# A change to a kernel

A Trainium2 kernel in raw Bass. Each change is traced through the code before it is run; then its result is given, and at the end why.

## The inputs

From the reference program:

~~~python
D_MODEL = 2048
BATCH = 1
SEQ = 256
DEPTH = 2
D_MIX = D_MODEL
GROUP = D_MIX // 4
MLA_HEADS = 4
MLA_NOPE = 128
MLA_ROPE = 64
MLA_V = GROUP // MLA_HEADS
MLA_QK = MLA_NOPE + MLA_ROPE
Q_LORA = 512
KV_LORA = 256
ROPE_BASE = 10000.0
ATT_BLOCK = 128
SC_WIDTH = GROUP
SC_K = 3
CF_WIDTH = GROUP
CF_K = 31
RET_HEADS = 4
RET_DV = GROUP // RET_HEADS
RET_DK = RET_DV // 2
RET_CHUNK = 128
D_FF = 5632
FFN_K = 3
PLE_DIM = 256
EPS = 1e-6
IN_SIZES = (Q_LORA, KV_LORA, MLA_ROPE,
            SC_WIDTH, SC_WIDTH, SC_WIDTH,
            CF_WIDTH, CF_WIDTH,
            RET_HEADS * RET_DK, RET_HEADS * RET_DK,
            RET_HEADS * RET_DV, RET_HEADS * RET_DV)
N_IN = sum(IN_SIZES)
F32 = jnp.float32
D_MIX_2 = D_MODEL
N_GROUPS = 4
GROUP_W = D_MIX_2 // N_GROUPS
HEAD_DIM = 128
N_HEADS = GROUP_W // HEAD_DIM
DIFF_QK_DIM = HEAD_DIM // 2
MOBA_BLOCK = 256
MOBA_TOPK = 3
MOBA_Q_CHUNK = 64
GLA_DK = HEAD_DIM // 2
GLA_DV = HEAD_DIM
GLA_RANK = 16
GLA_TAU = 16.0
Q_BLOCK = 128
def setup_inputs(seed=0):
    out = dict(first_inputs(seed))
    for name, value in second_inputs(seed + 1).items():
        if name != "x":
            out[name + "_2"] = value
    return out
def setup_inputs(seed=0):
    import zlib
    import numpy as np
    out = dict(_drawn_inputs(seed))
    spreads = {}
    factors = {'g_qa': 8.0,
     'g_kva': 8.0,
     'g_qn': 8.0,
     'g_kn': 8.0,
     'g_cf_ln': 5.729,
     'b_cf_ln': 6.252,
     'g_ret': 6.941,
     'g_ffn': 2.857,
     'g_pe': 8.0,
     'norm_g_2': 4.63,
     'fox_fb_2': 64.0,
     'diff_lam_2': 6.033,
     'diff_norm_g_2': 8.0,
     'gla_ba_2': 5.877,
     'gla_norm_g_2': 8.0,
     'final_norm_g_2': 7.635}
    for name, (base, spread) in spreads.items():
        noise = np.random.default_rng([zlib.crc32(name.encode()), seed]).standard_normal(out[name].shape)
        drawn = base * np.exp(spread * noise) if base else spread * noise
        out[name] = jnp.asarray(drawn.astype(out[name].dtype))
    for name, factor in factors.items():
        out[name] = (out[name] * factor).astype(out[name].dtype)
    return out
~~~

## The kernel

This version passes the check below. Parts that the changes do not touch are left out, as marked.

~~~python
from contextlib import ExitStack
import numpy as np
import concourse.bass as bass
from concourse import mybir
F32 = mybir.dt.float32
F32R = mybir.dt.float32r
I32 = mybir.dt.int32
ALU = mybir.AluOpType
ACT = mybir.ActivationFunctionType
AX = mybir.AxisListType.X
P = 128
T = 256
D = 2048
DC = D // P
L = 2
F = 5632
FC = F // P
NG = 4
GC = FC // NG
HEADS = 4
DVE_CF, POOL_CF = (0, 1), (2, 3)
EPS = 1e-6
RAW = 4
PI = float(np.pi)
LEVELS = (128, 64, 32, 16, 8, 4, 2, 1)
FINE = (16, 8, 4, 2, 1, 0)
A_ZQ, A_ZKV, A_ZKR, A_SCB, A_SCC, A_SCH, A_CFA, A_CFG, A_RQ, A_RK, A_RV, A_RG = (
    0, 512, 768, 832, 1344, 1856, 2368, 2880, 3392, 3648, 3904, 4416)
B_FQ, B_FF, B_FG, B_DQ, B_MQ, B_GQ, B_GA, B_GG = 0, 1536, 1540, 2052, 4100, 6148, 7172, 7188
def rotation(half, group):
    m = np.zeros((P, P), np.float32)
    for base in range(0, P, group):
        for i in range(half):
            m[base + half + i, base + i] = -1.0
            m[base + i, base + half + i] = 1.0
    return m
def rope_rows(rot, group):
    inv = (np.float32(500000.0) ** (-np.arange(0, rot, 2, dtype=np.float32) / np.float32(rot))).astype(np.float32)
    ang = (np.arange(T, dtype=np.float32)[:, None] * inv[None, :]).astype(np.float32)
    cos, sin = np.ones((P, T), np.float32), np.zeros((P, T), np.float32)
    for base in range(0, P, group):
        for i in range(rot):
            cos[base + i] = np.cos(ang[:, i % (rot // 2)].astype(np.float64))
            sin[base + i] = np.sin(ang[:, i % (rot // 2)].astype(np.float64))
    return cos, sin
def constant_blocks():
    k, q = np.arange(P)[:, None], np.arange(T)[None, :]
    blocks = {"ident": np.eye(P)}
    tri = np.where(np.arange(P)[None, :] <= np.arange(P)[:, None], 0.0, -1e30)
    blocks["causal"] = np.concatenate([tri, np.zeros((P, P)), tri], 1)
    blocks["rot_mla"] = rotation(32, 64)
    blocks["rot_diff"] = rotation(8, 64)
    blocks["rot_moba"] = rotation(16, 128)
    inv_mla = np.float32(10000.0) ** (-np.arange(0, 64, 2, dtype=np.float32) / np.float32(64))
    inv_ret = np.float32(1.0) / (np.float32(10000.0) ** np.linspace(0.0, 1.0, 32, dtype=np.float32))
    blocks["inv_freq"] = np.stack([inv_mla[np.arange(P) % 32], inv_ret[np.arange(P) % 32]], 1)
    for h in range(HEADS):
        lg = np.log(np.float32(1.0) - np.float32(2.0 ** (-5.0 - h)), dtype=np.float64)
        blocks[f"decay{h}"] = np.where(q >= k, np.exp(lg * np.maximum(q - k, 0)), 0.0) * 0.125
    s, t = np.arange(P)[:, None] % 32, np.arange(32)[None, :]
    fine = []
    for half in FINE:
        if half:
            m = (s // (2 * half) == t // (2 * half)) & (s % (2 * half) < half) & (t % (2 * half) >= half)
        else:
            m = s == t
        fine += [m * 0.125] * 2
    blocks["fine"] = np.concatenate(fine, 1)
    return {n: np.ascontiguousarray(b, dtype=np.float32) for n, b in blocks.items()}
CONST = constant_blocks()
CONST_AT, CONST_W = {}, 0
for _n, _b in CONST.items():
    CONST_AT[_n] = (CONST_W, _b.shape[1])
    CONST_W += _b.shape[1]
TABLES = np.concatenate(rope_rows(16, 64) + rope_rows(32, 128), 1)
for _k, _n in enumerate(("cos_diff", "sin_diff", "cos_moba", "sin_moba")):
    CONST_AT[_n] = (CONST_AT["decay0"][0] + _k * T, T)
VECTORS = (("g_mix", 16), ("g_qa", 4), ("g_kva", 2), ("g_qn", 2), ("g_kn", 2), ("w_sc", 12), ("w_cf", 124),
           ("b_cf", 4), ("g_cf_ln", 4), ("b_cf_ln", 4), ("g_ret", 4), ("g_ffn", 16), ("w_ffn_conv", 264),
           ("g_pe", 16), ("norm_g_2", 16), ("fox_fb_2", 1), ("diff_norm_g_2", 1), ("gla_ba_2", 2),
           ("gla_norm_g_2", 1), ("final_norm_g_2", 16))
class Run:
    def __init__(self, name, w, kt, m, count, col, src, k0=0, loop=False):
        self.name, self.w, self.kt, self.m, self.count, self.col = name, w, kt, m, count, col
        self.src, self.k0, self.loop, self.first = src, k0, loop, 0
def build(nc, d, out):
    with ExitStack() as ctx:
        _build(nc, d, out, ctx)
    return nc
def _build(nc, d, out, ctx):
    def sb(name, shape, dt=F32):
        return ctx.enter_context(nc.sbuf_tensor(name, shape, dt))
    x = sb("x", [P, DC, T])
    H = sb("H", [P, DC, 2 * T], F32R)
    raw = sb("raw", [P, RAW, 2048])
    whi = sb("whi", [P, 2, 2048], F32R)
    wlo = sb("wlo", [P, 2, 2048], F32R)
    cst = sb("cst", [P, CONST_W])
    cols = sb("cols", [P, 1024])
    ones = sb("ones", [P, P])
    eps = sb("eps", [P, 1])
    trig = sb("trig", [P, 4, T])
    neglam = sb("neglam", [P, L])
    lamv = sb("lamv", [P, 8])
    wa2 = trig[0:16, 0:L, :]
    pT_hl = sb("pT_hl", [P, L, 2, 2 * T], F32R)
    sqacc = sb("sqacc", [P, T])
    sqtmp = sb("sqtmp", [P, T])
    rms = sb("rms", [P, T])
    act_f = sqtmp
    rstd = sb("rstd", [P, 2 * T])
    tmp = sb("tmp", [P, 4, T])
    soft = sb("soft", [P, 2, 384])
    stat = sb("stat", [P, 16])
    counted = sb("unused", [P, 3])
    inv_rms = sb("inv_rms", [P, 4])
    probT = sb("probT", [P, 384])
    vtok = sb("vtok", [P, T])
    w4 = sb("w4", [P, 4, T])
    small = sb("small", [P, T])
    small2 = sb("small2", [P, T])
    area = nc.sbuf_tensor("z", [P, 32, T], F32)
    z = area.__enter__()
    area_y = nc.sbuf_tensor("y", [P, DC, T], F32)
    y = area_y.__enter__()
    area_y.__exit__(None, None, None)
    area_cq = nc.sbuf_tensor("cq", [P, 6, 2 * T], F32R)
    cq = area_cq.__enter__()
    area_cq.__exit__(None, None, None)
    area.__exit__(None, None, None)
    G = ctx.enter_context(nc.sbuf_tensor("G", [P, 2, GC, 2 * T], F32R))
    ctx.enter_context(nc.sbuf_tensor("rest_of_y", [P, 48 * T - 2 * GC * 2 * T], F32))
    bank = [ctx.enter_context(nc.psum_tensor(f"bank{b}", [P, 512], F32)) for b in range(4)]
    pS = ctx.enter_context(nc.psum_tensor("pS", [P, 512], F32))
    pT = ctx.enter_context(nc.psum_tensor("pT", [P, 512], F32))
    pO = ctx.enter_context(nc.psum_tensor("pO", [P, 512], F32))
    pX = ctx.enter_context(nc.psum_tensor("pX", [P, 512], F32))
    aux = [pS, pT, pO, pX]
    sems = {}
    def S(name):
        if name not in sems:
            sems[name] = ctx.enter_context(nc.semaphore(name))
        return sems[name]
    def C(name, a=0, b=None):
        at, w = CONST_AT[name]
        return cst[:, at + a:at + (w if b is None else b)]
# ... lines 147 to 153 left out
    def col(name, l, k=0):
        at = col_at[name, l] + k
        return cols[:, at:at + 1]
# ... lines 157 to 175 left out
    def straight(c0, step=P):
        return lambda i, j: c0 + (i * 4 + j) * step
    runs, by = [], {}
    def add(key, *a, **k):
        r = Run(key, *a, **k)
        r.first = sum(q.count for q in runs)
        runs.append(r)
        by[key] = r
# ... lines 184 to 215 left out
    def run_of(n):
        for r in runs:
            if r.first <= n < r.first + r.count:
                return r
        return None
    def groups(eng, r, tail):
        full = (r.count - tail) // 4 if r.loop else 0
        if full >= 2:
            with eng.Fori(0, full) as i:
                for j in range(4):
                    yield i, j
        else:
            full = 0
        for k in range(4 * full, r.count):
            yield k // 4, k % 4
    def at_run(r, i, j, ahead=0):
        return run_of(r.first + 4 * i + j + ahead) if isinstance(i, int) else r
    Y_ORDER = [[12, 13, 14, 15, 4, 5, 6, 7, 0, 1, 2, 3, 8, 9, 10, 11],
               [12, 13, 14, 15, 0, 1, 2, 3, 4, 5, 6, 7, 8, 9, 10, 11]]
    def zd(k):
        return z[:, (28 + k) % 32, :]
    def decay_at(v):
        return small2[:] if v % 2 == 0 else tmp[:, 2, :]
    def advance(beside, stages=2):
        for _ in range(stages if beside is not None else 0):
            next(beside, None)
    def finish(beside):
        for _ in beside:
            pass
    block = ctx.enter_context(nc.Block())
    @block.sync
    def _(sp):
        xs = d["x"][0].rearrange("(b t) f -> t b f", t=P)
        sp.dma_start(z[:, 0:16, :].rearrange("p (b c) t -> p b (c t)", b=2), xs).then_inc(S("x_in"), 16)
        for r in runs:
            for i, j in groups(sp, r, 0):
                n = r.first + j
                slot = n % RAW
                if not (isinstance(i, int) and n + 4 * i < RAW):
                    sp.wait_ge(S("lo_ready"), n + 4 * i - RAW + 1)
                src = r.w.rearrange("(k p) n -> p k n", p=P)[:, r.k0:r.k0 + r.kt, bass.ds(r.col(i, j), r.m)]
                sp.dma_start(raw[:, slot, 0:r.kt * r.m].rearrange("p (k m) -> p k m", m=r.m),
                             src).then_inc(S(f"raw{slot}"), 16)
        sp.wait_ge(S("out_stored"), 16 * 8)
    @block.gpsimd
    def _(pool):
        pool.memset(ones[:], 1.0).then_inc(S("pool_const"), 1)
        pool.memset(eps[:], EPS).then_inc(S("pool_const"), 1)
        for k, name in enumerate(("g_ready", "act_f32", "gate_silu")):
            pool.memset(counted[:, k:k + 1], 0.0).then_inc(S(name), 1)
        pool.memset(z[:, 16:20, :], 0.0).then_inc(S("stage_zero"), 1)
        done = {"sq": 0, "add": 0, "norm": 0, "g": 0, "tap": 0}
        def square_sum(final):
            if done["norm"]:
                pool.wait_ge(S("norm_sum"), done["norm"])
            done["norm"] += 1
            if done["g"]:
                pool.wait_ge(S("g_ready"), 1 + done["g"])
            if done["tap"]:
                pool.wait_ge(S("cf_pool"), done["tap"])
            for c in range(DC):
                pool.wait_ge(*final(c))
                if c > 1:
                    pool.wait_ge(S("pool_add"), done["add"])
                pool.tensor_tensor((sqtmp if c else sqacc)[:], x[:, c, :], x[:, c, :],
                                   ALU.mult).then_inc(S("pool_sq"), 1)
                done["sq"] += 1
                if c:
                    pool.wait_ge(S("pool_sq"), done["sq"])
                    ins = pool.tensor_tensor(sqacc[:], sqacc[:], sqtmp[:], ALU.add)
                    if c < DC - 1:
                        ins.then_inc(S("pool_add"), 1)
                        done["add"] += 1
                    else:
                        ins.then_inc(S("square_sum"), 1)
        def slab_of(key):
            return lambda c: (S("evac"), by[key].first + c + 1)
        def activations(l, g):
            r = by["up", l, g]
            base = (l * NG + g) * GC
            pool.wait_ge(S("square_sum"), done["norm"])
            for i, j in groups(pool, r, 2):
                if j % 2 == 0:
                    continue
# ... lines 300 to 328 left out
            square_sum(slab_of(("down", l, NG - 1)))
            square_sum(lambda c: (S("gated"), DC * l + c + 1))
        for l in range(L):
            for c in range(2):
                pair = 2 * l + c
                for v in range(len(LEVELS)):
                    pool.wait_ge(S("level_exp"), len(LEVELS) * pair + v + 1)
                    if pair or v > 1:
                        pool.wait_ge(S("level_done"), 9 * pair + max(v - 1, 0))
                    if pair and v == 0:
                        pool.wait_ge(S("gla_fine"), 2 * pair)
                    e = decay_at(v)
                    pool.tensor_tensor(w4[:, 2 * (v % 2), :], z[:, 2 + c, :], e, ALU.mult)
                    pool.tensor_tensor(w4[:, 2 * (v % 2) + 1, :], z[:, c, :], e, ALU.mult).then_inc(S("level_ready"), 1)
            square_sum(slab_of(("wout", l)))
    @block.tensor
    def _(pe):
        cnt = {}
        def nth(name):
            cnt[name] = cnt.get(name, 0) + 1
            return cnt[name]
        def run(key, operand=None, beside=None):
            r = by[key]
            for i, j in groups(pe, r, 0):
                n = r.first + j
                pe.wait_ge(S("lo_ready"), n + 4 * i + 1)
                if not (isinstance(i, int) and n + 4 * i < 4):
                    pe.wait_ge(S("evac"), n + 4 * i - 3)
                b = bank[n % 4]
                for k in range(r.kt):
                    if k == r.kt * 6 // 8:
                        advance(beside, 1)
                    if operand is not None and (isinstance(i, int) and i == 0 and j == 0 or r.loop and j == 0):
                        operand(k)
                    w = slice(k * r.m, (k + 1) * r.m)
                    o = b[0:r.m, 0:T]
                    pe.matmul(o, whi[:, n % 2, w], r.src[:, k, 0:T], start=k == 0, stop=False)
                    pe.matmul(o, whi[:, n % 2, w], r.src[:, k, T:2 * T], start=False, stop=False)
                    last = pe.matmul(o, wlo[:, n % 2, w], r.src[:, k, 0:T], start=False, stop=k == r.kt - 1)
                last.then_inc(S("slab_done"), 1)
                advance(beside, 1)
        def transposed(pieces):
            for rnd in range(0, len(pieces), 4):
                k = nth("setup_round")
                if k > 4:
                    pe.wait_ge(S("x_chunk"), k - 4)
                for q, piece in enumerate(pieces[rnd:rnd + 4]):
                    last = pe.transpose(aux[(k - 1) % 4][:, q * P:(q + 1) * P], piece, C("ident"))
                last.then_inc(S("setup_turn"), 1)
        def norm_sum():
            k = nth("norm")
            pe.wait_ge(S("square_sum"), k)
            pe.matmul(pX[:, 0:T], ones[:], sqacc[:], start=True, stop=True).then_inc(S("norm_sum"), 1)
        def norm_beside():
            yield
            norm_sum()
            yield
        def h_ready(base):
            return lambda c: pe.wait_ge(S("h_ready"), base + c + 1)
        def y_ready(base, block_):
            return lambda c: pe.wait_ge(S("h_ready"), base + Y_ORDER[block_].index(c) + 1)
        def sum_features(src, chunks, dst, wait, rows_=P):
            pe.wait_ge(*wait)
            for c in range(chunks):
                last = pe.matmul(dst, ones[0:rows_, :], src(c), start=c == 0, stop=c == chunks - 1)
            last.then_inc(S("feature_sum"), 1)
        def token_sums(srcs):
            for s, parts in enumerate(srcs):
                for t in range(2):
                    for m, (src, n) in enumerate(parts):
                        last = pe.matmul(pX[:, 2 * s + t:2 * s + t + 1], src[0:n, t * P:(t + 1) * P], ones[0:n, 0:1],
                                         start=m == 0, stop=m == len(parts) - 1, skip_group_check=True)
            last.then_inc(S("feature_sum"), 1)
        def spread(n):
            pe.wait_ge(S("inverted"), nth("spread"))
            for c in range(n):
                last = pe.matmul(pX[:, c * P:(c + 1) * P], inv_rms[:, c:c + 1].to_broadcast([P, P]), C("ident"),
                                 start=True, stop=True, skip_group_check=True)
            last.then_inc(S("spread"), 1)
        def head_sum():
            pe.wait_ge(S("head_sq"), nth("head_sq"))
            token_sums([[(small2, P)]])
        def scores(pairs, wait):
            k = nth("scores")
            pe.wait_ge(*wait)
            if k > 1:
                pe.wait_ge(S("masked"), k - 1)
            for a, b, q0, w in ((0, P, 0, P), (P, 3 * P, P, T)):
                for m, (q, kk) in enumerate(pairs):
                    last = pe.matmul(pS[:, a:b], q[:, q0:q0 + P], kk[:, 0:w], start=m == 0, stop=m == len(pairs) - 1)
            last.then_inc(S("scores"), 1)
        def turn_probs(unit):
            k = nth("turn")
            pe.wait_ge(S("probs"), k)
            for b in range(3):
                last = pe.transpose(pT[:, b * P:(b + 1) * P], soft[:, unit, b * P:(b + 1) * P], C("ident"))
            last.then_inc(S("probs_turned"), 1)
        def turn_v(v):
            k = nth("turn_v")
            if k > 1:
                pe.wait_ge(S("head_out"), k - 1)
            for b in range(2):
                last = pe.transpose(pO[:, T + b * P:T + (b + 1) * P], v[:, b * P:(b + 1) * P], C("ident"))
            last.then_inc(S("v_turned"), 1)
        def prob_v():
            k = nth("pv")
            pe.wait_ge(S("probT"), k)
            pe.wait_ge(S("vtok"), k)
            pe.matmul(pO[:, 0:T], vtok[:, 0:P], probT[:, 0:T], start=True, stop=False)
            pe.matmul(pO[:, P:T], vtok[:, P:T], probT[:, T:384], start=False, stop=True).then_inc(S("head_pv"), 1)
        def rotate(mats, wait):
            pe.wait_ge(*wait)
            for o, (lhs, src) in enumerate(mats):
                last = pe.matmul(pX[0:lhs.shape[1], o * T:(o + 1) * T], lhs, src, start=o == 0, stop=True,
                                 skip_group_check=True)
            last.then_inc(S("rotated"), 1)
        def free_rotate(lhs, src):
            k = nth("rope")
            if k > 1:
                pe.wait_ge(S("rope_done"), k - 1)
            pe.matmul(pX[:, 0:T], lhs, src, start=True, stop=True).then_inc(S("rotated"), 1)
        def heads(qkv, fox=None):
            def first(h):
                q, kk, _ = qkv[h]
                if fox is None:
                    scores([(q, kk)], (S("rope_done"), cnt["ropes"]))
                else:
                    fox_scores(h, q, kk, fox)
# ... lines 457 to 467 left out
        def fox_scores(h, q, kk, l):
            k = nth("scores")
            pe.wait_ge(S("fox_cum"), l + 1)
            if k > 1:
                pe.wait_ge(S("masked"), k - 1)
            pick = C("ident")[0:HEADS, h:h + 1].to_broadcast([HEADS, T])
            for a, b, q0, w in ((0, P, 0, P), (P, 3 * P, P, T)):
                pe.matmul(pS[:, a:b], q[:, q0:q0 + P], kk[:, 0:w], start=True, stop=False)
                pe.matmul(pS[:, a:b], w4[0:HEADS, 0, q0:q0 + P], pick[:, 0:w], start=False, stop=False)
                last = pe.matmul(pS[:, a:b], pick[:, q0:q0 + P], w4[0:HEADS, 1, 0:w], start=False, stop=True)
            last.then_inc(S("scores"), 1)
        def ret_heads(l):
# ... lines 480 to 486 left out
            for h in range(HEADS):
# ... lines 488 to 491 left out
                pe.wait_ge(S("rope_done"), cnt["rope"])
                pe.matmul(pT[:, 0:T], rk[:, 0:P], rq, start=True, stop=False, skip_group_check=True)
                pe.matmul(pT[:, T:384], rk[:, P:T], rq[:, P:T], start=False, stop=True,
                          skip_group_check=True).then_inc(S("ret_scores"), 1)
                yield
# ... lines 497 to 514 left out
            def sums():
                pe.wait_ge(S("mla_sq"), nth("mla"))
                token_sums([[(w4[:, 2 * m, :], P), (w4[:, 2 * m + 1, :], 64)] for m in range(2)])
# ... lines 518 to 539 left out
        def ropes(lhs, key, chunk):
            pe.wait_ge(S("head_out"), cnt["pv"])
            for c in range(8):
                pe.wait_ge(S("evac"), by[key].first + c + 1)
                free_rotate(lhs, z[:, (chunk + c) % 32, :])
                yield
            cnt["ropes"] = cnt["rope"]
# ... lines 547 to 596 left out
        def fox_heads(l):
            yield
            yield
            yield
            yield
            yield from heads([(z[:, 12 + h, :], z[:, 16 + h, :], z[:, 20 + h, :]) for h in range(HEADS)], l)
            yield from ropes(C("rot_diff"), ("diff", l), 28)
# ... lines 604 to 606 left out
            def first(h, s):
                q, kk = zd(h)[64 * s:64 * s + 64], zd(4 + h)[64 * s:64 * s + 64]
                scores([(q, kk)], (S("rope_done"), cnt["ropes"]))
# ... lines 610 to 682 left out
            finish(beside)
            beside = diff_heads(l)
            run(("moba", l), None, beside)
            finish(beside)
            finish(heads([(z[:, 12 + h, :], z[:, 16 + h, :], z[:, 20 + h, :]) for h in range(HEADS)]))
            hbase += DC
            run(("wout", l), y_ready(hbase, 1))
            hbase += DC
        norm_sum()
        for rnd in range(8):
            pe.wait_ge(S("final_chunk"), 2 * rnd + 2)
            b = bank[rnd % 4]
            if rnd >= 4:
                pe.wait_ge(S("final_evac"), rnd - 3)
            for q in range(2):
                for t in range(2):
                    last = pe.transpose(b[:, t * T + q * P:t * T + (q + 1) * P],
                                        z[:, 2 * rnd + q, t * P:(t + 1) * P], C("ident"))
            last.then_inc(S("final_turn"), 1)
    @block.scalar
    def _(act):
        cnt = {}
        def nth(name):
            cnt[name] = cnt.get(name, 0) + 1
            return cnt[name]
        def link(ins):
            k = nth("link")
            ins.then_inc(S("act_order"), 1)
            act.wait_ge(S("act_order"), k)
        def split_hi(r, i, j, ahead):
            rr = at_run(r, i, j, ahead)
            if rr is None:
                return
            n = r.first + j + ahead
            w = rr.kt * rr.m
            act.wait_ge(S(f"raw{n % RAW}"), 16 * (n // RAW + 1 + i))
            act.activation(whi[:, n % 2, 0:w], raw[:, n % RAW, 0:w], ACT.Copy).then_inc(S("hi_ready"), 1)
        def run(key, beside=None):
            r = by[key]
            for i, j in groups(act, r, 2):
                act.wait_ge(S("slab_done"), r.first + j + 4 * i + 1)
                split_hi(r, i, j, 2)
                yield i, j
                advance(beside)
        def root(dst, src, mean):
            act.activation(dst, src, ACT.Sqrt, scale=mean, bias=eps[:]).then_inc(S("root"), 1)
        def norm():
            act.wait_ge(S("norm_sum"), nth("norm"))
            act.activation(rms[:], pX[:, 0:T], ACT.Sqrt, scale=1.0 / D, bias=eps[:]).then_inc(S("rms"), 1)
        def h_hi(src, name, base):
            for c in range(DC):
                if name:
                    act.wait_ge(S(name), base + c + 1)
                act.activation(H[:, c, 0:T], src(c), ACT.Copy).then_inc(S("h_hi"), 1)
        def y_hi(block_, lo, hi):
            for c in Y_ORDER[block_][lo:hi]:
                act.activation(H[:, c, 0:T], y[:, c, :], ACT.Copy).then_inc(S("h_hi"), 1)
        def norm_h():
            k = nth("norm_h")
            norm()
            h_hi(lambda c: tmp[:, c % 4, :], "h_f32", DC * (k - 1))
        def x_hi(g, l, name, base):
            for c in range(DC):
                act.wait_ge(S(name), base + (c // 2 + 1 if name == "x_chunk" else c + 1))
                act.activation(H[:, c, 0:T], x[:, c, :], ACT.Copy, scale=col(g, l, c)).then_inc(S("h_hi"), 1)
        def exp_rows(unit):
            k = nth("exp")
            act.wait_ge(S("row_max"), k)
            for b, (lo, hi) in enumerate(((0, P), (P, 384))):
                last = act.activation(soft[:, unit, lo:hi], soft[:, unit, lo:hi], ACT.Exp,
                                      bias=stat[:, 4 * unit + b:4 * unit + b + 1],
                                      accum_out=stat[:, 4 * unit + 2 + b:4 * unit + 3 + b])
            last.then_inc(S("exp"), 1)
        def take_probs():
            k = nth("take")
            act.wait_ge(S("probs_turned"), k)
            if cnt["v"] > 1:
                act.wait_ge(S("head_pv"), cnt["v"] - 1)
            act.activation(probT[:], pT[:, 0:384], ACT.Copy).then_inc(S("probT"), 1)
        def take_v():
            k = nth("v")
            act.wait_ge(S("v_turned"), k)
            if k > 1:
                act.wait_ge(S("head_pv"), k - 1)
            act.activation(vtok[:], pO[:, T:2 * T], ACT.Copy).then_inc(S("vtok"), 1)
        def square_head():
            act.wait_ge(S("head_pv"), cnt["v"])
            act.activation(small2[:], pO[:, 0:T], ACT.Square).then_inc(S("head_sq"), 1)
        def root_head():
            act.wait_ge(S("feature_sum"), nth("fs"))
            root(rstd[:, 0:T], pX[:, 0:T], 1.0 / P)
        def root_tokens(columns, mean):
            act.wait_ge(S("feature_sum"), nth("fs"))
            if "spread" in cnt:
                act.wait_ge(S("spread"), cnt["spread"])
            nth("spread")
            root(inv_rms[:, 0:columns], pX[:, 0:columns], mean)
        def heads():
            exp_rows(0)
            yield
            for h in range(HEADS):
                take_v()
                if h + 1 < HEADS:
                    exp_rows((h + 1) % 2)
                yield
                take_probs()
                yield
                yield
        def gates(key, chunk, first=0, beside=None):
            for i, j in run(key, beside):
                k = 4 * i + j
                if k >= first:
                    act.wait_ge(S("evac"), by[key].first + k + 1)
                    act.activation(z[:, (chunk + k) % 32, :], z[:, (chunk + k) % 32, :],
                                   ACT.Silu).then_inc(S("gate"), 1)
        def ret_heads(l):
# ... lines 799 to 822 left out
            act.wait_ge(S("lora_f32"), 2 * (l + 1))
            act.activation(cq[:, :, 0:T], z[:, 0:6, :], ACT.Copy).then_inc(S("cq_hi"), 1)
            yield
        def mla_heads(l):
            def squares(h):
                if h:
                    act.wait_ge(S("mla_rope"), cnt["mla"])
                act.activation(w4[:, 0, :], z[:, h, :], ACT.Square)
                act.activation(w4[0:64, 1, :], z[0:64, 4 + h, :], ACT.Square)
                act.activation(w4[:, 2, :], z[:, 8 + 2 * h, :], ACT.Square)
                act.activation(w4[0:64, 3, :], small[0:64, :], ACT.Square).then_inc(S("mla_sq"), 1)
# ... lines 834 to 853 left out
        def gla_heads(l):
# ... lines 855 to 860 left out
            for c in range(2):
# ... lines 862 to 867 left out
                for e in range(2):
                    src, dst = (pS, pT)[e], soft[:, e, :]
                    act.activation(dst[:, P:T], src[:, P:T], ACT.Copy, scale=0.125)
                    for o in (0, T):
                        act.activation(dst[0:64, o + 64:o + P], src[0:64, o + 64:o + P], ACT.Copy, scale=0.125)
                        for row in (0, 64):
                            last = act.activation(dst[row:row + 32, o + row + 32:o + row + 64],
                                                  src[row:row + 32, o + row + 32:o + row + 64], ACT.Copy, scale=0.125)
                    last.then_inc(S("gla_coarse"), 1)
                yield
                for e in range(2):
                    act.wait_ge(S("gla_fine"), 2 * (2 * l + c + 1))
                    act.wait_ge(S("gla_coarse"), 2 * (2 * l + c) + e + 1)
                    act.wait_ge(S("head_pv"), cnt["v"])
                    act.activation(probT[:], soft[:, e, :], ACT.Copy).then_inc(S("probT"), 1)
                    take_v()
                    yield
# ... lines 885 to 888 left out
        def fox_heads(l):
            act.wait_ge(S("fox_x"), l + 1)
            f = w4[0:HEADS, :, :]
            link(act.activation(f[:, 2, :], small2[0:HEADS, :], ACT.Abs))
            link(act.activation(f[:, 2, :], f[:, 2, :], ACT.Exp, scale=-1.0))
            act.activation(f[:, 2, :], f[:, 2, :], ACT.Ln, bias=1.0).then_inc(S("fox_ln"), 1)
            yield
            yield
            yield from heads()
# ... lines 898 to 901 left out
                exp_rows(1)
                yield
                take_v()
                yield
                take_probs()
                yield
                square_head()
                yield
                root_tokens(2, 1.0 / P)
                if h + 1 < HEADS:
                    exp_rows(0)
                yield
            yield
        act.dma_start(cst[:], d["const"]).then_inc(S("const_in"), 16)
        act.wait_ge(S("stage_zero"), 1)
        zc = z[:, 16:20, :].rearrange("p a t -> p (a t)")
        for part, tile, v, w in vector_loads():
            act.dma_start(zc[part:part + v.shape[0], tile * P:tile * P + w], v).then_inc(S("vec_in"), 16)
        act.dma_start(z[:, 20:24, :].rearrange("p (l b) f -> p l b f", l=L)[:, 0],
                      d["p"][0, 0].rearrange("(b t) f -> t b f", t=P)).then_inc(S("p_in"), 16)
        act.dma_start(z[:, 20:24, :].rearrange("p (l b) f -> p l b f", l=L)[:, 1],
                      d["p"][1, 0].rearrange("(b t) f -> t b f", t=P)).then_inc(S("p_in"), 16)
        act.dma_start(z[:, 24:26, :].rearrange("p l t -> p (l t)"),
                      d["diff_lam_2"].rearrange("l a e -> (l a e)").partition_broadcast(P)).then_inc(S("small_in"), 16)
        act.dma_start(z[:, 26, :].bitcast(I32), d["positions"][0].partition_broadcast(P)).then_inc(S("small_in"), 16)
        for k in range(2):
            act.wait_ge(S("setup_turn"), 11 + k)
            act.activation(pT_hl[:, k, :, 0:T], aux[(10 + k) % 4][:, :].rearrange("p (c t) -> p c t", c=2),
                           ACT.Copy).then_inc(S("p_hi"), 1)
        act.wait_ge(S("angles"), 4)
        act.activation(trig[:], trig[:], ACT.Sin).then_inc(S("trig"), 1)
        act.wait_ge(S("lam_sums"), 4)
        act.activation(lamv[:, 4:8], lamv[:, 0:4], ACT.Exp).then_inc(S("lam_exp"), 1)
        r0 = runs[0]
        split_hi(r0, 0, 0, 0)
        split_hi(r0, 0, 1, 0)
        act.wait_ge(S("cols_ready"), 2)
        x_hi("g_mix", 0, "x_chunk", 0)
        norm()
        for l in range(L):
            gates(("ret", l), 16, 8)
            beside = ret_heads(l)
            for key in ("zq", "zkr", "cfg", "cfa"):
                for i, j in run((key, l), beside):
                    if key == "cfg":
                        act.wait_ge(S("evac"), by["cfg", l].first + 4 * i + j + 1)
                        act.activation(z[:, 8 + 4 * i + j, :], z[:, 8 + 4 * i + j, :],
                                       ACT.Sigmoid).then_inc(S("cf_gate"), 1)
            finish(beside)
            for key in ("qn", "qr", "kv"):
                for _ in run((key, l)):
                    pass
            beside = mla_heads(l)
            for _ in run(("sc", l), beside):
                pass
            finish(beside)
            act.wait_ge(S("feature_sum"), nth("fs"))
            act.wait_ge(S("cf_centred"), 4 * (l + 1))
            act.activation(z[:, 20:24, :], z[:, 16:20, :], ACT.Square).then_inc(S("cf_sq"), 1)
            act.wait_ge(S("evac"), by["sc", l].first + 12)
            act.wait_ge(S("head_out"), 8 * (l + 1))
            y_hi(0, 0, 12)
            act.wait_ge(S("feature_sum"), nth("fs"))
            root(rstd[:, 0:T], pX[:, 0:T], 1.0 / 512)
            for c in range(4):
                act.wait_ge(S("cf_scaled"), 4 * l + c + 1)
                act.activation(y[:, 8 + c, :], z[:, 16 + c, :], ACT.Silu,
                               bias=col("b_cf_ln", l, c)).then_inc(S("cf_y"), 1)
            act.wait_ge(S("cf_y"), 4 * (l + 1))
            y_hi(0, 12, 16)
            for _ in run(("wo", l)):
                pass
            norm_h()
            for g in range(NG + 1):
                if g < NG:
                    base = (l * NG + g) * GC
                    for i, j in run(("up", l, g)):
# ... lines 979 to 982 left out
                        else:
                            act.wait_ge(S("act_f32"), 1 + pair + 1)
                            act.activation(G[:, g % 2, bass.ds(2 * i + j // 2, 1), 0:T].rearrange("p a t -> p (a t)"),
                                           act_f[:], ACT.Copy).then_inc(S("g_hi"), 1)
                if g:
                    for _ in run(("down", l, g - 1)):
# ... lines 989 to 1015 left out
            finish(beside)
            beside = diff_heads(l)
            gates(("moba", l), 12, 12, beside)
            finish(beside)
            act.wait_ge(S("head_out"), 8 * L + 16 * l + 12)
            for k, _ in enumerate(heads()):
                y_hi(1, k, min(k + 1, 12))
            act.wait_ge(S("head_out"), 8 * L + 16 * (l + 1))
            y_hi(1, 12, 16)
            for _ in run(("wout", l)):
                pass
            if l == 0:
                x_hi("norm_g_2", 1, "evac", by["wout", l].first)
            norm()
        for rnd in range(8):
            act.wait_ge(S("final_evac"), rnd + 1)
            act.dma_start(out[0].rearrange("(b t) f -> t b f", t=P)[:, :, 2 * rnd * P:(2 * rnd + 2) * P],
                          raw[:, rnd // 4, (rnd % 4) * 512:(rnd % 4 + 1) * 512].rearrange(
                              "p (b f) -> p b f", b=2)).then_inc(S("out_stored"), 16)
    @block.vector
    def _(dve):
        cnt = {}
        def nth(name):
            cnt[name] = cnt.get(name, 0) + 1
            return cnt[name]
        def link(ins, name="dve_order"):
            k = nth(name)
            ins.then_inc(S(name), 1)
            dve.wait_ge(S(name), k)
        def split_lo(r, i, j, ahead):
            rr = at_run(r, i, j, ahead)
            if rr is None:
                return
            n = r.first + j + ahead
            w = rr.kt * rr.m
            dve.wait_ge(S("hi_ready"), n + 4 * i + 1)
            dve.tensor_tensor(wlo[:, n % 2, 0:w], raw[:, n % RAW, 0:w], whi[:, n % 2, 0:w].bitcast(F32),
                              ALU.subtract).then_inc(S("lo_ready"), 1)
        def run(key, beside=None):
            r = by[key]
            for i, j in groups(dve, r, 2):
                dve.wait_ge(S("slab_done"), r.first + j + 4 * i + 1)
                yield i, j, bank[(r.first + j) % 4]
                split_lo(r, i, j, 2)
                advance(beside)
        def to_z(key, chunk, m=P, scaled=True, beside=None):
            for i, j, b in run(key, beside):
                o = z[0:m, (chunk + 4 * i + j) % 32, :]
                if scaled:
                    dve.tensor_tensor(o, b[0:m, 0:T], rms[0:m, :], ALU.mult).then_inc(S("evac"), 1)
                else:
                    dve.tensor_copy(o, b[0:m, 0:T]).then_inc(S("evac"), 1)
        def rooted(n=T, o=0):
            dve.wait_ge(S("root"), nth("root"))
            link(dve.reciprocal(rstd[:, o:o + n], rstd[:, o:o + n]))
        def inverse():
            dve.wait_ge(S("rms"), nth("rms"))
            link(dve.reciprocal(rms[:], rms[:]))
        def invert(columns):
            dve.wait_ge(S("root"), nth("root"))
            dve.reciprocal(inv_rms[:, 0:columns], inv_rms[:, 0:columns]).then_inc(S("inverted"), 1)
        def norm_h(g, l):
            inverse()
            k0 = DC * (nth("norm_h") - 1)
            h0 = DC * (nth("h") - 1)
            def rest(c):
                dve.wait_ge(S("h_hi"), h0 + c + 1)
                dve.tensor_tensor(H[:, c, T:2 * T], tmp[:, c % 4, :], H[:, c, 0:T].bitcast(F32),
                                  ALU.subtract).then_inc(S("h_ready"), 1)
            for c in range(DC):
                dve.scalar_tensor_tensor(tmp[:, c % 4, :], x[:, c, :], col(g, l, c), rms[:],
                                         ALU.mult, ALU.mult).then_inc(S("h_f32"), 1)
                if c:
                    dve.wait_ge(S("h_f32"), k0 + c)
                    rest(c - 1)
            dve.wait_ge(S("h_f32"), k0 + DC)
            rest(DC - 1)
        def x_lo(g, l):
            h0 = DC * (nth("h") - 1)
            for c in range(DC):
                dve.wait_ge(S("h_hi"), h0 + c + 1)
                dve.scalar_tensor_tensor(H[:, c, T:2 * T], x[:, c, :], col(g, l, c), H[:, c, 0:T].bitcast(F32),
                                         ALU.mult, ALU.subtract).then_inc(S("h_ready"), 1)
        def scaled(dst, b, m=P):
            return dve.tensor_tensor(dst, b[0:m, 0:T], rms[0:m, :], ALU.mult)
        def y_lo(block_, lo, hi):
            for k in range(lo, hi):
                c = Y_ORDER[block_][k]
                dve.wait_ge(S("h_hi"), DC * cnt["h"] + k + 1)
                dve.tensor_tensor(H[:, c, T:2 * T], y[:, c, :], H[:, c, 0:T].bitcast(F32),
                                  ALU.subtract).then_inc(S("h_ready"), 1)
        def residual(key):
            for i, j, b in run(key):
                xc = x[:, bass.ds(4 * i + j, 1), :].rearrange("p a t -> p (a t)")
                dve.tensor_tensor(xc, xc, b[:, 0:T], ALU.add).then_inc(S("evac"), 1)
        def link_in_loop(ins, i, j, per=1, at=0):
            k = cnt.get("looplink", 0) + (4 * i + j) * per + at + 1
            ins.then_inc(S("dve_loop_order"), 1)
            dve.wait_ge(S("dve_loop_order"), k)
        def loops_end(r, per=1):
            cnt["looplink"] = cnt.get("looplink", 0) + r.count * per
        def mask_max(unit, scale):
            k = nth("mask")
            dve.wait_ge(S("scores"), k)
            link(dve.scalar_tensor_tensor(soft[:, unit, :], pS[:, 0:384], scale, C("causal"), ALU.mult, ALU.add),
                 "masked")
            dve.tensor_reduce(stat[:, 8:9], soft[:, unit, 0:P], AX, ALU.max)
            link(dve.tensor_reduce(stat[:, 9:10], soft[:, unit, P:384], AX, ALU.max))
            link(dve.tensor_scalar(stat[:, 4 * unit:4 * unit + 2], stat[:, 8:10], -1.0, None, ALU.mult), "row_max")
# ... lines 1125 to 1141 left out
        def head_out(dst, gate=None):
            k = nth("out")
            dve.wait_ge(S("head_pv"), k)
            if gate is None:
                dve.tensor_copy(dst, pO[:, 0:T]).then_inc(S("head_out"), 1)
            else:
                dve.wait_ge(S("gate"), nth("gate"))
                dve.tensor_tensor(dst, pO[:, 0:T], gate, ALU.mult).then_inc(S("head_out"), 1)
        def head_normed(dst, gate, g, scale=1.0):
            nth("out")
            dve.wait_ge(S("spread"), nth("spread"))
            dve.wait_ge(S("gate"), nth("gate"))
            link(dve.scalar_tensor_tensor(sq2[:], gate, g, pX[:, 0:T], ALU.mult, ALU.mult))
            dve.scalar_tensor_tensor(dst, pO[:, 0:T], scale, sq2[:], ALU.mult, ALU.mult).then_inc(S("head_out"), 1)
        sq2 = tmp[:, 0, :]
        def rope(src, cos, sin, px, rows_=P):
            link(dve.tensor_tensor(tmp[0:rows_, 1, :], px, sin, ALU.mult))
            link(dve.tensor_tensor(src, src, cos, ALU.mult))
            return dve.tensor_tensor(src, src, tmp[0:rows_, 1, :], ALU.add)
        def heads(outs, scale):
            mask_max(0, scale)
            yield
            for h in range(HEADS):
                probs(None, h % 2)
                if h + 1 < HEADS:
                    mask_max((h + 1) % 2, scale)
                yield
                yield
                head_out(*outs[h])
                yield
        def cf_taps(l):
            for c in DVE_CF:
                u, o = z[:, 28 + c, :], z[:, 16 + c, :]
                link(dve.tensor_scalar(o, u, col("w_cf", l, 30 * 4 + c), col("b_cf", l, c), ALU.mult, ALU.add),
                     "cf_taps")
                yield
                for s in range(1, 31):
                    link(dve.scalar_tensor_tensor(o[:, s:T], u[:, 0:T - s], col("w_cf", l, (30 - s) * 4 + c),
                                                  o[:, s:T], ALU.mult, ALU.add), "cf_taps")
                    yield
# ... lines 1182 to 1187 left out
            def normed(h):
                head_normed(y[:, 12 + h, :], z[:, 24 + h, :], col("g_ret", l, h))
# ... lines 1190 to 1252 left out
        def ropes(cos, sin, chunk):
            for c in range(8):
                dve.wait_ge(S("rotated"), nth("rot"))
                link(rope(z[:, (chunk + c) % 32, :], cos, sin, pX[:, 0:T]), "rope_done")
                yield
# ... lines 1258 to 1328 left out
            def normed(h):
                head_normed(y[:, 4 + h, :], zd(12 + h), col("diff_norm_g_2", l), 1.0 - li)
# ... lines 1331 to 1360 left out
                                  ALU.subtract).then_inc(S("p_ready"), 1)
        dve.wait_ge(S("cols_ready"), 2)
        dve.wait_ge(S("small_in"), 32)
        dve.wait_ge(S("const_in"), 16)
        link(dve.tensor_copy(z[:, 27, :], z[:, 26, :].bitcast(I32)))
        inv = C("inv_freq")
        c1 = 6.28125
        c2 = float(np.round((2 * np.pi - c1) * 2 ** 19) / 2 ** 19)
        c3 = float(2 * np.pi - c1 - c2)
        magic = 1.5 * 2 ** 23
        for g in range(2):
            link(dve.tensor_scalar(z[:, 28, :], z[:, 27, :], inv[:, g:g + 1], None, ALU.mult))
            for s, shift in ((0, 0.25), (1, 0.0)):
                a, nn, r = z[:, 28, :], z[:, 29, :], trig[:, 2 * g + s, :]
                link(dve.tensor_scalar(nn, a, 1.0 / (2 * PI), shift, ALU.mult, ALU.add))
                link(dve.tensor_scalar(nn, nn, magic, None, ALU.add))
                link(dve.tensor_scalar(nn, nn, magic, None, ALU.subtract))
                link(dve.scalar_tensor_tensor(r, nn, -c1, a, ALU.mult, ALU.add))
                link(dve.scalar_tensor_tensor(r, nn, -c2, r, ALU.mult, ALU.add))
                link(dve.scalar_tensor_tensor(r, nn, -c3, r, ALU.mult, ALU.add))
                link(dve.tensor_scalar(r, r, 2 * PI * shift, PI, ALU.add, ALU.min))
                link(dve.tensor_scalar(r, r, -PI, None, ALU.max), "angles")
        lamw = z[:, 24:26, :].rearrange("p l (a e) -> p l a e", a=4)
        for l in range(L):
            for s in range(2):
                link(dve.tensor_tensor(z[:, 28, 0:64], lamw[:, l, 2 * s, :], lamw[:, l, 2 * s + 1, :], ALU.mult))
                link(dve.tensor_reduce(lamv[:, 2 * l + s:2 * l + s + 1], z[:, 28, 0:64], AX, ALU.add), "lam_sums")
        dve.wait_ge(S("lam_exp"), 1)
        for l in range(L):
            li = 0.8 - 0.6 * float(np.exp(-0.3 * l))
            link(dve.tensor_scalar(neglam[:, l:l + 1], lamv[:, 5 + 2 * l:6 + 2 * l], lamv[:, 4 + 2 * l:5 + 2 * l], -li,
                                   ALU.subtract, ALU.add))
        dve.wait_ge(S("trig"), 1)
        r0 = runs[0]
        split_lo(r0, 0, 0, 0)
        split_lo(r0, 0, 1, 0)
        x_lo("g_mix", 0)
        inverse()
        for l in range(L):
            to_z(("ret", l), 16)
            beside = ret_heads(l)
            to_z(("zq", l), 0, beside=beside)
            for i, j, b in run(("zkr", l), beside):
                scaled(small[0:64, :], b, 64).then_inc(S("evac"), 1)
            to_z(("cfg", l), 8, beside=beside)
            for i, j, b in run(("cfa", l), beside):
                c = 4 * i + j
                dve.wait_ge(S("cf_gate"), 4 * l + c + 1)
                link(scaled(z[:, 28 + c, :], b))
                dve.tensor_tensor(z[:, 28 + c, :], z[:, 28 + c, :], z[:, 8 + c, :], ALU.mult).then_inc(S("evac"), 1)
            finish(beside)
            taps = cf_taps(l)
            to_z(("qn", l), 0, P, False)
            to_z(("qr", l), 4, 64, False)
            to_z(("kv", l), 8, P, False)
            beside = mla_heads(l)
            for i, j, b in run(("sc", l), beside):
                k = 4 * i + j
                advance(taps, 8)
                if k < 8:
                    scaled(y[:, 4 + k, :] if k < 4 else z[:, 20 + k, :], b).then_inc(S("evac"), 1)
                else:
                    c = k - 8
                    link(scaled(tmp[:, 3, :], b))
                    u, o = z[:, 24 + c, :], tmp[:, 2, :]
                    link(dve.tensor_tensor(u, u, tmp[:, 3, :], ALU.mult))
                    link(dve.tensor_scalar(o, u, col("w_sc", l, 8 + c), None, ALU.mult))
                    for s in (1, 2):
                        link(dve.scalar_tensor_tensor(o[:, s:T], u[:, 0:T - s], col("w_sc", l, (2 - s) * 4 + c),
                                                      o[:, s:T], ALU.mult, ALU.add))
                    dve.tensor_tensor(y[:, 4 + c, :], y[:, 4 + c, :], o, ALU.mult).then_inc(S("evac"), 1)
            finish(taps)
            finish(beside)
# ... lines 1434 to 1472 left out
                dve.tensor_tensor(tmp[:, 0, :], b[:, 0:T], rms[:], ALU.mult).then_inc(S("evac"), 1)
# ... lines 1474 to 1510 left out
        for rnd in range(8):
            dve.wait_ge(S("final_turn"), rnd + 1)
            dve.tensor_copy(raw[:, rnd // 4, (rnd % 4) * 512:(rnd % 4 + 1) * 512],
                            bank[rnd % 4][:]).then_inc(S("final_evac"), 1)
def kernel(**inputs):
    import concourse.bacc as bacc
    from concourse.bass_utils import run_bass_kernel_spmd
    nc = bacc.Bacc("TRN2", target_bir_lowering=False, num_devices=1)
    arrays, aps = {}, {}
    constants = {"const": np.concatenate(list(CONST.values()), 1), "tables": TABLES}
    for name, a in {**inputs, **constants}.items():
        a = np.ascontiguousarray(a)
        arrays[f"in_{name}"] = a
        aps[name] = nc.dram_tensor(f"in_{name}", a.shape, mybir.dt.from_np(a.dtype), kind="ExternalInput").ap()
    out = nc.dram_tensor("out_0", (1, T, D), F32, kind="ExternalOutput").ap()
# ... lines 1526 to 1529 left out
~~~

## The check

Each version is built for the chip and then run in the instruction-level simulator with its race detector on. The run must end, and the outputs must be finite and agree with the reference within bounds. A version can fail by a data race, a semaphore race, a deadlock, NaN or inf, wrong values, a read of memory that it has not written, or a refusal by the build. The simulator fills memory that was never written with NaN and refuses most reads of bytes that still belong to an earlier tile. The race detector takes semaphore waits and drains, with what follows from them, as order. Queue order serves between TensorE's matmuls and transposes, except in the row-tile case below; on another engine it does not order a compute instruction's write after an earlier compute instruction's read, whatever the distance. It also counts as data races, when nothing orders them, two engines on one PSUM bank and 32-partition quadrant, reads included; two matmuls from different row tiles of one tiling mode into one bank and quadrant; and two Pool instructions in which different Q7 cores both read or both write the same 16 partitions, the cores being counted from each operand's start partition. A wait on an engine's compute instruction covers its earlier compute instructions. Most reads of SBUF or PSUM bytes last written under another tensor's name are refused, padding included.

## Change 1, to the kernel above

~~~diff
--- before.py
+++ after.py
@@ -21,6 +21,7 @@
 DVE_CF, POOL_CF = (0, 1), (2, 3)
 EPS = 1e-6
 RAW = 4
+AHEAD = 3
 PI = float(np.pi)
 LEVELS = (128, 64, 32, 16, 8, 4, 2, 1)
 FINE = (16, 8, 4, 2, 1, 0)
@@ -92,9 +93,11 @@
         return ctx.enter_context(nc.sbuf_tensor(name, shape, dt))
     x = sb("x", [P, DC, T])
     H = sb("H", [P, DC, 2 * T], F32R)
-    raw = sb("raw", [P, RAW, 2048])
-    whi = sb("whi", [P, 2, 2048], F32R)
-    wlo = sb("wlo", [P, 2, 2048], F32R)
+    area_raw = nc.sbuf_tensor("raw", [P, RAW, 2048], F32)
+    raw = area_raw.__enter__()
+    area_raw.__exit__(None, None, None)
+    wlo = sb("wlo", [P, RAW, 2048], F32R)
+    whi = sb("whi", [P, RAW, 2048], F32R)
     cst = sb("cst", [P, CONST_W])
     cols = sb("cols", [P, 1024])
     ones = sb("ones", [P, P])
@@ -252,7 +255,7 @@
                 n = r.first + j
                 slot = n % RAW
                 if not (isinstance(i, int) and n + 4 * i < RAW):
-                    sp.wait_ge(S("lo_ready"), n + 4 * i - RAW + 1)
+                    sp.wait_ge(S("slab_done"), n + 4 * i - RAW + 1)
                 src = r.w.rearrange("(k p) n -> p k n", p=P)[:, r.k0:r.k0 + r.kt, bass.ds(r.col(i, j), r.m)]
                 sp.dma_start(raw[:, slot, 0:r.kt * r.m].rearrange("p (k m) -> p k m", m=r.m),
                              src).then_inc(S(f"raw{slot}"), 16)
@@ -362,9 +365,9 @@
                         operand(k)
                     w = slice(k * r.m, (k + 1) * r.m)
                     o = b[0:r.m, 0:T]
-                    pe.matmul(o, whi[:, n % 2, w], r.src[:, k, 0:T], start=k == 0, stop=False)
-                    pe.matmul(o, whi[:, n % 2, w], r.src[:, k, T:2 * T], start=False, stop=False)
-                    last = pe.matmul(o, wlo[:, n % 2, w], r.src[:, k, 0:T], start=False, stop=k == r.kt - 1)
+                    pe.matmul(o, whi[:, n % RAW, w], r.src[:, k, 0:T], start=k == 0, stop=False)
+                    pe.matmul(o, whi[:, n % RAW, w], r.src[:, k, T:2 * T], start=False, stop=False)
+                    last = pe.matmul(o, wlo[:, n % RAW, w], r.src[:, k, 0:T], start=False, stop=k == r.kt - 1)
                 last.then_inc(S("slab_done"), 1)
                 advance(beside, 1)
         def transposed(pieces):
@@ -716,12 +719,13 @@
             n = r.first + j + ahead
             w = rr.kt * rr.m
             act.wait_ge(S(f"raw{n % RAW}"), 16 * (n // RAW + 1 + i))
-            act.activation(whi[:, n % 2, 0:w], raw[:, n % RAW, 0:w], ACT.Copy).then_inc(S("hi_ready"), 1)
+            act.activation(whi[:, n % RAW, 0:w], raw[:, n % RAW, 0:w], ACT.Copy).then_inc(S("hi_ready"), 1)
         def run(key, beside=None):
             r = by[key]
-            for i, j in groups(act, r, 2):
-                act.wait_ge(S("slab_done"), r.first + j + 4 * i + 1)
-                split_hi(r, i, j, 2)
+            for i, j in groups(act, r, AHEAD):
+                if not (isinstance(i, int) and r.first + j + 4 * i == 0):
+                    act.wait_ge(S("slab_done"), r.first + j + 4 * i)
+                split_hi(r, i, j, AHEAD)
                 yield i, j
                 advance(beside)
         def root(dst, src, mean):
@@ -935,6 +939,7 @@
         r0 = runs[0]
         split_hi(r0, 0, 0, 0)
         split_hi(r0, 0, 1, 0)
+        split_hi(r0, 0, 2, 0)
         act.wait_ge(S("cols_ready"), 2)
         x_hi("g_mix", 0, "x_chunk", 0)
         norm()
@@ -1049,14 +1054,14 @@
             n = r.first + j + ahead
             w = rr.kt * rr.m
             dve.wait_ge(S("hi_ready"), n + 4 * i + 1)
-            dve.tensor_tensor(wlo[:, n % 2, 0:w], raw[:, n % RAW, 0:w], whi[:, n % 2, 0:w].bitcast(F32),
+            dve.tensor_tensor(wlo[:, n % RAW, 0:w], raw[:, n % RAW, 0:w], whi[:, n % RAW, 0:w].bitcast(F32),
                               ALU.subtract).then_inc(S("lo_ready"), 1)
         def run(key, beside=None):
             r = by[key]
-            for i, j in groups(dve, r, 2):
+            for i, j in groups(dve, r, AHEAD):
                 dve.wait_ge(S("slab_done"), r.first + j + 4 * i + 1)
                 yield i, j, bank[(r.first + j) % 4]
-                split_lo(r, i, j, 2)
+                split_lo(r, i, j, AHEAD)
                 advance(beside)
         def to_z(key, chunk, m=P, scaled=True, beside=None):
             for i, j, b in run(key, beside):
@@ -1394,6 +1399,7 @@
         r0 = runs[0]
         split_lo(r0, 0, 0, 0)
         split_lo(r0, 0, 1, 0)
+        split_lo(r0, 0, 2, 0)
         x_lo("g_mix", 0)
         inverse()
         for l in range(L):
~~~

### Trace

1. The diff, hunk by hunk.
   - `AHEAD = 3`: a new constant.
   - Buffers: `raw` is entered and exited, so its bytes are free when `wlo` [P, 4, 2048] is allocated. `whi` grows from 2 to 4 slots.
   - SP: the wait before a reload of `raw` moves from `lo_ready` to `slab_done`, same count.
   - PE: `whi` and `wlo` are indexed `n % RAW`.
   - ACT: `whi` index `n % RAW`. `run` uses tail and lookahead 3 and waits `slab_done` one lower, with no wait at slab 0.
   - ACT and DVE setup: a third split, for slab 2.
   - DVE: `wlo` index `n % RAW`, lookahead 3, its `slab_done` wait kept.

2. Space and aliasing. Before: 32 KiB + 16 + 16 = 64 KiB per partition. After: `wlo` over `raw` 32 KiB + `whi` 32 = 64 KiB. There is no growth. Does `wlo` sit exactly on `raw`? The pattern is that of `area_y` then `area_cq`: exit, then allocate the next at the same stack point. Both are [P, 4, 2048] of 4 bytes, so slot s of one is slot s of the other.

3. Are bytes read under a foreign name? Slab n: the DMA writes `raw[:, slot, 0:w]`. ACT reads `raw` and writes `whi`. DVE reads `raw` and writes `wlo` on the same bytes, after `hi_ready` n+1. PE reads `wlo[:, n % RAW, w]` after `lo_ready` n+1. Each read follows a write under its own name over the same `kt * m` width. The DVE subtract is fp32 with output and first input at identical addresses, not a shifted overlap, so the Trainium skill's VectorE warning about partially overlapping operands does not bite. This closes.

4. Reload of a slot. Slab n=4, slot 0: SP waits `slab_done` >= 4 - 4 + 1 = 1, so slab 0's matmuls have finished. Those followed `lo_ready` 1, which followed `hi_ready` 1, so ACT's read and DVE's write of slot 0 are also behind. Middle trip, n=101: wait 98, slab 97 done, slot 1 for both. The ordering is transitive and closes.

5. ACT writing `whi`. At slab n it waits `slab_done` >= n, so slab n-1 is done, and writes slot (n+3) % 4 = (n-1) % 4. At n=0 it writes slot 3, never used before. At n=1 it waits 1 and writes slot 0, last read by slab 0. The DMA for slab n+3 waits `slab_done` >= n, the same value. `raw` count at n=1: slab 4, slot 0, 16 * (4 // 4 + 1 + 0) = 32, the second load. This closes.

6. Loops with tail 3. For a 16-slab looped run: full = (16 - 3) // 4 = 3, so slabs 0..11 loop and 12..15 are unrolled. The furthest lookahead in the loop is 11 + 3 = 14 < 16, so `at_run` returning `r` is right. In the tail, 13 + 3 = 16 goes through `run_of` to the next run. The setup splits cover 0, 1 and 2, and lookahead begins at 3, so every slab is split once.

7. Does the earlier ACT order create a cycle? ACT at slab n needs raw of n+3, which needs slabs up to n-1. PE at slab n needs `lo_ready` n+1, produced by DVE after slab n-3. Neither depends on slab n itself. No deadlock here.

8. The lowered ACT wait also ordered other things. Formerly, leaving `run(key)` on ACT implied that the run's last slab had finished. Now it implies only the last but one. Which later ACT writes lean on that? The candidates are buffers that PE reads as `r.src`: `H`, `G`, `cq`.

9. `H` after `("wo", l)`: `norm_h` calls `norm`, which waits `norm_sum`. PE issues that sum in order after the run, and the square sum needs the run's output evacuated. The write is covered. `H` before `y_hi(0, 0, 12)`: `act.wait_ge(S("evac"), by["sc", l].first + 12)` covers the last `sc` slab. `y_hi(1, ...)`: `gates` on `moba` waits `evac` for slab 15 of that run. Covered.

10. `G`: `up` of group g+1 writes the half that `down` of g-1 read. The first ACT wait of the `up` run is `slab_done` >= its `first`, which means all earlier slabs are done. Covered. Parts of the `up` body and lines 989 to 1015 are left out, so they are not judged.

11. `H` after `("wout", 0)`. The lines are `for _ in run(("wout", l)): pass`, then `x_hi("norm_g_2", 1, "evac", by["wout", l].first)`. PE runs `wout` behind `y_ready`, whose `h_ready` counts cover the `H` chunks that `y_hi` and `y_lo` wrote; each output slab contracts over all of them. With first = f and 16 slabs, the last ACT trip is slab f+15. It waits `slab_done` >= f+15, meaning slabs f..f+14 are done. Slab f+15 may be in progress.

12. Does the rest of that trip wait for slab f+15? `split_hi` waits the raw load of f+18, whose SP wait is `slab_done` >= f+18-3 = f+15: the same fact again. Then `x_hi` at c=0 waits `evac` >= f+1 and writes `H[:, 0, 0:T]`. DVE increments `evac` per slab, so this says only that slab f is out. At c=14 the wait is f+15, slab f+14. Only c=15 waits f+16. So ACT's writes of chunks 0 to 14 have no order after PE's reads of those chunks in slab f+15.

13. Could something else close it? `norm()` comes after `x_hi`. DVE's `x_lo` waits `h_hi`, and DVE itself waited for slab f+15 in `residual`, so its own writes are safe, but ACT takes no wait on that. In the version before, `slab_done` >= f+16 closed it. The Trainium skill's overview states that the engines run in parallel and synchronize only through semaphores, so time alone does not order these accesses.

14. Weighing. Slots, aliasing, counts and space close. The open fault is the unordered ACT write of `H` against the last `wout` slab of layer 0, present on every schedule as a missing order. Wrong values could follow, but the race detector meets the pair itself. The forecast is a data race on `H`.

Verdict before the run: it fails with a data race (chance of passing: 6 in 100).

### Result

The version failed with a data race.

~~~text
RaceCondition: Single-core race (core 0)
WRITE(H) without proper synchronization with prior op READ(H) which is PE instruction #24444, but this WRITE is only synchronized with PE instructions through #24441.
Prior Instruction I-17487 :  PE Matmult out=[dt.float32@bank3_set:[[512, 128], [1, 256]]] in=[dt.float32r@H_set:[[8192, 128], [1, 256]], dt.float32r@wlo_set+6144:[[8192, 128], [1, 128]]] start_tensor_calc=False stop_tensor_calc=False tile_size=(128, 128) tile_position=(0, 0) 
Current Instruction I-24527 : ACT Activation wait:S[evac]>=573 out=[dt.float32r@H_set:[[8192, 128], [1, 256]]] in=[dt.float32@x_set:[[4096, 128], [1, 256]], 0, dt.float32@cols_set+964:[[1024, 128], [1, 1]], 0] func=ActivationFunctionType.Copy  update:S[h_hi]++1
~~~

## Trying a fix

Steps 11 to 13 found this: `evac` >= 573 is the c=0 wait of `x_hi` with first 572; PE #24444, on `bank3` and `wlo` slot 3 (offset 6144), belongs to slab 587. ACT needs `slab_done` 588 before its first `H` write.

~~~diff
--- before.py
+++ after.py
@@ -1031,4 +1031,5 @@
                 pass
             if l == 0:
+                act.wait_ge(S("slab_done"), by["wout", l].first + DC)
                 x_hi("norm_g_2", 1, "evac", by["wout", l].first)
             norm()
~~~

The wait puts every matmul of slab 587 before the first `H` write, as the older run wait did. It cannot deadlock: the splits for slab 587 were issued in the trip of slab 584, and its `H` chunks were ready earlier. The lookahead stays 3 and no space is added. The remaining risk is a second lost order in left-out ACT lines of the last layer, though layer 0 already ran the same kinds of run before the stop. Chance of passing: 88 in 100.

The patched version passed the check.

The run confirms that one wait after `wout` of layer 0 suffices: no other code that follows a trip of `run` needed the old bound for the check. The patched version was not run on a chip. It cures the fault, and gives up only the overlap of the `H` writes with slab 587, which no per-slab count could order more finely. `first + DC` counts 16 slabs, a length that the left-out lines set. No printed line shows another place to mend.

## Why change 1 failed

The rule comes from the message: a write to `H` must be ordered after PE's earlier read of it. In the passing kernel ACT's last wait in `run` for `wout`, `act.wait_ge(S("slab_done"), r.first + j + 4 * i + 1)`, protected the same `x_hi` line.

A chip is exposed too: the Trainium skill's overview says engines run in parallel, ordered only by semaphores, and calls unsynchronized access a real hazard. Whether the two overlap in time there was not run.

The trace in hindsight. Steps 11 to 13 decided it. The message bears out chunk 0; chunks 1 to 14 share the missing order by the code, but the message names no other pair.

Step 8's list of candidates, "`H`, `G`, `cq`", rests partly on the left-out lines that build the runs. Step 9's claim on `norm_h` after `wo` also leans on left-out lines, as does step 10's run order. The patched version adds a wait at one place only and leaves the lowered wait in `run` as it is everywhere else. Its pass therefore bears out steps 9 and 10 under the check, along with the slot indexing, aliasing and lookahead of steps 2 to 7.

To carry over. When a wait in a shared pipeline loop is lowered, check what code after the loop took from its last wait, above all the next overwrite of an operand that the final slab still reads.
